# A change to a kernel

A Trainium2 kernel in raw Bass. Each change is traced through the code before it is run; then its result is given, and at the end why.

## The inputs

From the reference program:

~~~python
D_MODEL = 1024
BATCH = 1
SEQ = 2048
DEPTH = 1
D_MIX = D_MODEL
POOL_WINDOWS = (2, 4, 8, 16)
N_POOL_GROUPS = len(POOL_WINDOWS)
POOL_WIDTH = D_MIX // 4
POOL_GROUP = POOL_WIDTH // N_POOL_GROUPS
DIFF_WIDTH = D_MIX // 2
DIFF_HEAD_DIM = 64
DIFF_HEADS = DIFF_WIDTH // (2 * DIFF_HEAD_DIM)
SB_WIDTH = D_MIX - POOL_WIDTH - DIFF_WIDTH
SB_HEAD_DIM = 64
SB_HEADS = SB_WIDTH // SB_HEAD_DIM
D_IN = POOL_WIDTH + 3 * DIFF_WIDTH + 3 * SB_WIDTH
D_FF = -(-(8 * D_MODEL) // (3 * 256)) * 256
Q_BLOCK = 128
EPS = 1e-6
_first_inputs = first_inputs
_narrow_inputs = first_inputs
CHUNK = 128
MIX_WIDTH = D_MODEL
GMLP_WIDTH = MIX_WIDTH // 2
GMLP_GROUP_DIM = 128
N_GMLP_GROUPS = GMLP_WIDTH // GMLP_GROUP_DIM
RET_WIDTH = MIX_WIDTH - GMLP_WIDTH
RET_HEAD_DIM = 128
N_RET_HEADS = RET_WIDTH // RET_HEAD_DIM
ROPE_THETA = 10000.0
PROJ_SIZES = [GMLP_WIDTH, GMLP_WIDTH, GMLP_WIDTH, RET_WIDTH, RET_WIDTH, RET_WIDTH, RET_WIDTH]
PROJ_WIDTH = sum(PROJ_SIZES)
def setup_inputs(seed=0):
    out = dict(first_inputs(seed))
    for name, value in second_inputs(seed + 1).items():
        if name != "x":
            out[name + "_2"] = value
    return out
def setup_inputs(seed=0):
    import zlib
    import numpy as np
    out = dict(_drawn_inputs(seed))
    spreads = {}
    factors = {'lam_q1': 8.0, 'g_pre_2': 2.8, 'ret_gn_g_2': 2.67}
    for name, (base, spread) in spreads.items():
        noise = np.random.default_rng([zlib.crc32(name.encode()), seed]).standard_normal(out[name].shape)
        drawn = base * np.exp(spread * noise) if base else spread * noise
        out[name] = __import__('jax').numpy.asarray(drawn.astype(out[name].dtype))
    for name, factor in factors.items():
        out[name] = (out[name] * factor).astype(out[name].dtype)
    return out
~~~

## The kernel

This version passes the check below. Parts that the changes do not touch are left out, as marked.

~~~python
import itertools
import math
from collections import deque
from contextlib import ExitStack
import numpy as np
import concourse.bass as bass
from concourse import mybir
F32 = mybir.dt.float32
FR = mybir.dt.float32r
I32 = mybir.dt.int32
BF = mybir.dt.bfloat16
ACT = mybir.ActivationFunctionType
ALU = mybir.AluOpType
AX = mybir.AxisListType.X
S = 2048
D = 1024
CT = 512
NC = S // CT
# ... lines 19 to 88 left out
class Ring:
    def __init__(self, n, held=()):
        self.held = [()] * n
        self.n = 0
        for i, h in enumerate(held):
            self.held[i] = tuple(h)
    def take(self, *freed):
        i = self.n % len(self.held)
        self.n += 1
        before, self.held[i] = self.held[i], freed
        return i, before
    def skip(self, n):
        self.n += n
    def all_held(self):
        return tuple(e for h in self.held for e in h)
def blocks_in():
    return [("u", 0, 0)] + [("q", 256 + 256 * i, i) for i in range(2)] + [("k", 768 + 256 * i, i) for i in range(2)] \
        + [("v", 1280 + 256 * i, i) for i in range(2)] + [("q", 1792, 2), ("k", 2048, 2), ("v", 2304, 2)]
def ffn_order():
    order = [("g", 0), ("u", 0)]
    for g in range(1, NG):
        order += [("g", g), ("d", g - 1), ("u", g)]
    return order + [("d", NG - 1)]
def mix_units():
    units = []
    for p in range(2):
        a, c = 2 * p, 2 * p + 1
        units.append(("g", p, [[(128 * a, 128), (512 + 128 * a, 128)], [(128 * c, 128), (512 + 128 * c, 128)], [(1024 + 256 * p, 256)]]))
    for h in range(4):
        o = 1536 + 128 * h
        units.append(("r", h, [[(o, 128), (o + 512, 128)], [(o + 1024, 128), (o + 1536, 128)]]))
    return [units[0], units[2], units[1], units[3], units[4], units[5]]
def blocks_chunk():
    r = [("w_out", "cols", [(256 * i, 256)]) for i in range(4)]
    for kind, g in ffn_order():
        r.append(("w_down", "rows", 256 * g) if kind == "d" else ("w_gate" if kind == "g" else "w_up", "cols", [(256 * g, 256)]))
    r += [("w_in_2", "cols", q) for unit in mix_units() for q in unit[2]]
    return r + [("w_out_2", "cols", [(256 * i, 256)]) for i in range(4)]
def softmax_cost(c, w):
    return (5.0 if c == 0 else 3.5) + 3.5 * w / 512
def sticks_cost(c, w):
    return (3.0 if c == 0 else 2.5) + 2.1 * w / 512
def attention_cost(c):
    widths = [CT if kb < c else 128 * qt + 128 for qt in range(4) for kb in range(c + 1)]
    return sum(4 * softmax_cost(c, w) + 4 * sticks_cost(c, w) for w in widths) + 20
def order_of_work():
    steps = []
    do = steps.append
    blocks = [("w_in", "cols", [(c0, 256)]) for _ in range(NC) for _, c0, _ in blocks_in()] + NC * blocks_chunk()
    wt = {"split": 0, "loaded": 0, "used": 0}
    wslot = [(), ()]
    proj_done, att_done = set(), set()
    pool_stored, att_stored = {}, {c: [] for c in range(NC)}
    kv_first = {}
    def rstd(stream, key, n, c0, width, after, src="ss"):
        do(("rstd", key, n, c0, width, tuple(after), src, tuple(used_rstd[stream])))
        del used_rstd[stream][:]
    used_rstd = {"proj": [], "att": []}
    def projections():
        bank = Ring(4)
        staged = Ring(4)
        mm = {"n": 0}
        late = []
        puts = []
        def put_later(step):
            if puts:
                do(puts.pop(0))
            if step:
                puts.append(step)
        def unit():
            mm["n"] += 1
            return mm["n"] - 1
        def flush(held=0):
            while late:
                late.pop(0)(held)
        def load_half():
            n = wt["loaded"]
            if n < 2 * len(blocks):
                do(("load_w", n, blocks[n // 2]))
                wt["loaded"] += 1
        def split_half():
            n = wt["split"]
            if n < 2 * len(blocks) and n // 2 <= wt["used"]:
                do(("split_w", n, wslot[(n // 2) % 2]))
                wt["split"] += 1
                load_half()
        def next_weights(ahead=True):
            w = wt["used"]
            while wt["split"] < 2 * w + 2:
                split_half()
            wt["used"] += 1
# ... lines 180 to 187 stand in the diff
                evs = None
                if evr:
                    evs = [evr.take(("xh", rd, g, k), ("xl", rd, g, k)) for k in (2 * kp, 2 * kp + 1)]
                do(("turn_x", rd, g, (2 * kp, 2 * kp + 1), b, before, made, kind, free, evs))
        def norm_scale(nm, c, g, engines, after=()):
            rstd("proj", (nm, c, g), 2, 2 * g, 1024, [("sq", nm, c, t) for t in (2 * g, 2 * g + 1)])
            for t in (2 * g, 2 * g + 1):
                do(("scale", nm, c, t, engines[t], (("rstd", nm, c, g),) + tuple(after)))
                used_rstd["proj"].append(("xs", nm, c, t))
        def scaled(nm, c, g):
            return tuple(("xs", nm, c, t) for t in (2 * g, 2 * g + 1))
        def f_block(w, rd, first, done):
            banks = []
            for f in range(2):
                u = unit()
                b, before = bank.take(done("frees", f, u, None))
                banks.append((u, b))
                if first:
                    do(("gemm_f", u, w, f, 0, range(8), b, before, rd))
                    yield 2.9
                else:
                    do(("gemm_f", u, w, f, None, range(4), b, before, rd))
                    yield 2.8
                    do(("gemm_f", u, w, f, None, range(4, 8), b, (), rd))
                    done("do", f, u, b)
                    if f == 0:
                        split_half()
                    yield 2.8
            if first:
                flush(2)
                split_half()
                for f, (u, b) in enumerate(banks):
                    do(("gemm_f", u, w, f, 1, range(8), b, (), rd))
# ... lines 221 to 227 stand in the diff
                for w, done in zip(ws, dones):
                    u = unit()
# ... lines 230 to 235 stand in the diff
                            done("do", g, u, b)
                            if g or len(ws) == 1:
                                split_half()
                        yield 2.9
        def gw_steps():
            for g in range(4):
                do(("load_gw", g, (("zero", 1),) if g == 0 else (("gws", g - 1), ("gwm", g - 1))))
                for _ in range(4):
                    yield
                b, before = bank.take(("gwm", g))
                do(("make_gw", g, b, before))
                yield
        def ada_steps():
            for na in range(26):
                if na < 24:
                    do(("load_ada", na // 3, na % 3, na))
                if na >= 2:
                    do(("ada", (na - 2) // 3, (na - 2) % 3, na - 2))
                yield
                yield
            b, before = bank.take(("modc",))
            do(("ada_cols", b, before))
            bb = [bank.take(("gpa", n)) for n in range(2)]
            do(("ada_rows", bb))
            kv_first[1] = (("gp", 1), ("gpm", 1))
            kv_first[2] = kv_first[3] = (("gp", 1), ("gpm", 1), ("modc",))
            yield
        do(("start",))
        for t in range(4):
            do(("load_x", "n1", 0, t, ()))
            if t < 2:
                do(("constants_first", t))
        for _ in range(3):
            load_half()
        do(("load_constants",))
        big_free = {0: (), 1: ()}
        ada = itertools.chain(ada_steps(), gw_steps())
        us_all = (("zero", 1),)
        for g in range(2):
            for t in (2 * g, 2 * g + 1):
                do(("square", "n1", 0, t, "xh", "xs", t, (("x", "n1", 0, t),)))
            norm_scale("n1", 0, g, MIXED)
        for c in range(NC):
            rd = ("n1", c)
            turn_round(rd, 0, scaled("n1", c, 0), "n1", big_free[0])
            late.append(lambda held, c=c, rd=rd, free=big_free[1]: turn_round(rd, 1, scaled("n1", c, 1), "n1", free, None, held))
            for nblk, (kind, c0, idx) in enumerate(blocks_in()):
                w = next_weights()
                if kind == "v":
                    def done(what, g, u, b):
                        if what == "frees":
                            return ("ql", u)
                        s, before = staged.take(("qst", u))
                        do(("store_v", c, u, b, s, before, 2 * idx, g))
                        put_later(("put_v", c, u, s, 2 * idx, g))
                    for cost in t_block([w], rd, [done]):
                        if nblk >= 1 and (c, nblk) >= (0, 4):
                            next(ada, None)
                        yield cost
                    us = mm["n"] - 2, mm["n"] - 1
                else:
                    def done(what, f, u, b):
                        nonlocal us_all
                        if what == "frees":
                            return ("uc", u) if kind == "u" else ("ql", u)
                        s, before = staged.take(("ust" if kind == "u" else "qst", u))
                        if kind == "u":
                            do(("store_u", c, u, b, s, before, f))
                            put_later(("put_u", c, u, s, f))
                            us_all = us_all + (("ust", u),)
                        else:
                            do(("store_qk", c, u, kind, b, s, before, 2 * idx + f))
                            put_later(("put_qk", c, u, kind, s, 2 * idx + f))
                    for cost in f_block(w, rd, nblk == 0, done):
                        if nblk >= 1 and (c, nblk) >= (0, 4):
                            next(ada, None)
                        yield cost
                if nblk == 0 and c == 0:
                    do(("constants",))
                if nblk == 1:
                    do(("pool_load", c, us_all, scaled("n1", c, 0) + scaled("n1", c, 1)))
                elif nblk in (2, 3):
                    do(("pool_sums", c, nblk - 2))
                elif nblk == 4:
                    for f in range(2):
                        b, before = bank.take(("po", c, f))
                        do(("pool_mix", c, f, b, before))
                elif nblk == 5:
                    do(("pool_store", c))
                    pool_stored[c] = (("pst", c),)
                    for t in range(4):
                        do(("load_x", "n1" if c < 3 else "y", (c + 1) % NC, t, (("pst", c), ("pm", c, 1))))
                elif nblk in (7, 8) and c < 3:
                    g = nblk - 7
                    for t in (2 * g, 2 * g + 1):
                        do(("square", "n1", c + 1, t, "xh", "xs", t, (("x", "n1", c + 1, t), ("xp", rd, 1, 7))))
                    norm_scale("n1", c + 1, g, MIXED)
            put_later(None)
            big_free = {0: (("mm", us[0]),), 1: (("mm", us[1]),)}
            proj_done.add(c)
            yield 0
        qk_staged = staged.all_held()
        y_free = {0: (("xp", ("n1", 3), 1, 7),), 1: (("xp", ("n1", 3), 1, 7),)}
        def load_y(c, g):
            do(("load_y", c, g, pool_stored[c] + tuple(att_stored[c]) + y_free[g]))
        gb_free = qk_staged
        rows_free = (("gps",),)
        yield "att", 0
        for g in range(2):
# ... lines 345 to 351 stand in the diff
                def done(what, g, u, b):
                    if what == "frees":
                        return ("res", u)
                    do(("add_out", c, u, b, g, 256 * i))
                    if i == 3:
                        for t in (2 * g, 2 * g + 1):
                            do(("square", "n2", c, t, "xh", "xs", t, (("res", u), ("xp", rd, g, 7))))
                        norm_scale("n2", c, g, MIXED)
# ... lines 360 to 368 stand in the diff
            gates = {s: (("xp", rd2, 1, 7),) for s in range(4)}
            made = {}
            for kind, g in ffn_order():
                w = next_weights()
                if kind == "g":
                    held = []
                    def done(what, f, u, b):
                        if what == "frees":
                            return ("sg", u)
                        held.append((u, b))
                        if f:
                            s = 2 * (g % 2)
                            do(("gate", c, held, s, gates[s] + gates[s + 1]))
                    yield from f_block(w, rd2, g == 0, done)
                elif kind == "u":
                    made[g] = ()
                    def done(what, f, u, b):
                        if what == "frees":
                            return ("up", u)
                        s = 2 * (g % 2) + f
                        do(("up", c, u, b, s, f, held[f][0], at_free))
                        gates[s] = (("ah", u), ("al", u))
                        made[g] += (("ah", u), ("al", u))
                    yield from f_block(w, rd2, False, done)
                    if g == NG - 1:
                        big_free = {0: (("mm", mm["n"] - 1),), 1: (("mm", mm["n"] - 1),)}
                else:
                    if g == NG - 2:
                        do(("load_row", "final_norm_g", c, rows_free))
                    ev_free = gb_free
                    for t in range(4):
                        for n in range(2):
                            u = unit()
                            b, before = bank.take(("res", u))
                            do(("gemm_d", u, w, t, n, b, before, made[g]))
                            do(("add_out", c, u, b, t, 512 * n, 512))
                            yield 1.4
                        if t == 1:
                            split_half()
                        if g == NG - 1:
                            free = tuple(e for h in gates.values() for e in h)
                            do(("weigh_row", c, t, (("res", u),) + free))
                            do(("square", "fin", c, t, "xh", "junk", t, (("res", u),) + junk_last))
                            do(("square", "pre", c, t, "xs", "junk", 4 + t, (("yw", c, t), ("sq", "fin", c, t))))
                            junk_last = (("sq", "pre", c, t),)
                            if t % 2:
                                gg = t // 2
                                do(("rstd_pair", c, gg, tuple(used_rstd["proj"])))
                                used_rstd["proj"] = []
                                for s in (t - 1, t):
                                    do(("scale", "pre", c, s, MIXED[s], (("rstd", "pre", c, gg),)))
                                    used_rstd["proj"].append(("xs", "pre", c, s))
                    at_free = (("mm", u),)
                    wslot[w % 2] = (("mm", u),)
            at_last = at_free
            evr = Ring(8, [ev_free] * 8)
            rd = ("pre", c)
            turn_round(rd, 0, scaled("pre", c, 0), "pre", big_free[0], evr)
            late.append(lambda held, rd=rd, free=big_free[1], evr=evr: turn_round(rd, 1, scaled("pre", c, 1), "pre", free, evr, held))
            for t in range(4):
                do(("final_norm", c, t))
                used_rstd["proj"].append(("fn", c, t))
            rows_free = (("fn", c, 3),)
            do(("load_tables", c, at_last + gb_free + junk_last))
            pb_held = [(("xp", rd, 0, 7),)] * 2 + [(("xp", rd, 1, 7),)] * 2
            pbn = 0
            small = Ring(12)
            all4 = bank
            bank = Ring(2, all4.held[0:2])
            turns, keys = Ring(1, all4.held[2:3]), Ring(1, all4.held[3:4])
            small_first = None
            yb_after = None
            ystores = []
            grow = Ring(2)
            pending = deque()
            tmp_after = ()
            def run():
                pending.popleft()()
            def take_small(*freed):
                i, before = small.take(*freed)
# ... lines 449 to 520 left out
            for kind, idx, req in mix_units():
                bufs, last = [], []
# ... lines 523 to 525 left out
                def taken(i):
# ... lines 527 to 529 left out
                    buf_after = pb_held[buf]
                    pb_held[buf] = None
                    bufs.append(buf)
                    last.append(None)
                    def done(what, g, u, b):
                        if what == "frees":
                            return ("pc", u)
                        do(("take_p", u, b, buf, g, buf_after))
                        last[i] = u
                    return done
                groups = [[0, 1]] + [[i] for i in range(2, len(req))] if not nun else [[i] for i in range(len(req))]
                for blk in groups:
                    ws, dones = [], []
                    for i in blk:
                        ws.append(next_weights(len(blk) == 1))
                        dones.append(taken(i))
                        pbn += 1
                    for cost in t_block(ws, rd, dones):
                        if small_first is None and count >= 4:
                            small_first = yb_after = evr.all_held() + gb_free
                        count += 1
                        want = nsteps * count // total
                        while nsteps - len(pending) < want:
                            run()
                        if not nun and count == 4:
                            do(("angles", c, at_last))
                        if not nun and count == 8:
                            do(("rotary_tables", c))
                            tmp_after = (("cs", c),)
                        yield cost
                while pending:
                    run()
                toks = [(("pc", u),) for u in last]
                pending.extend(gmlp_steps(idx, bufs, toks) if kind == "g" else ret_steps(idx, bufs, toks))
                nun += 1
            big_free = {0: (("mm", mm["n"] - 2),), 1: (("mm", mm["n"] - 1),)}
            rd = ("y2", c)
            yfr = tuple(pb_held[2]) + tuple(pb_held[3])
            do(("load_y2", c, 0, tuple(ystores) + yfr))
            def turn_y2(i, kp):
                b, before = bank.take(("xh", rd, i, 2 * kp + 1), ("xl", rd, i, 2 * kp), ("xl", rd, i, 2 * kp + 1))
                do(("turn_x", rd, i, (2 * kp, 2 * kp + 1), b, before, (("y2", c, i),), "y2", big_free[i], None))
            while pending:
                run()
                yield 0.6
                if len(pending) in (5, 4, 3):
                    turn_y2(0, 5 - len(pending))
                if len(pending) == 2:
                    b, before = bank.take(("xh", rd, 0, 6), ("xl", rd, 0, 6))
                    do(("turn_x", rd, 0, (6,), b, before, (("y2", c, 0),), "y2", big_free[0], None))
                    do(("load_y2", c, 1, (("xp", rd, 0, 6),)))
            for kp in range(3):
                turn_y2(1, kp)
            b, before = bank.take(("xh", rd, 1, 6), ("xl", rd, 1, 6))
            do(("turn_x", rd, 1, (6,), b, before, (("y2", c, 1),), "y2", big_free[1], None))
            for i in range(2):
                b, before = bank.take(("xh", rd, i, 7), ("xl", rd, i, 7))
                do(("turn_x", rd, i, (7,), b, before, (("ry", c, 3),), "y2b", big_free[i], None))
            y_free = {0: (("ry", c, 3),), 1: (("xp", rd, 1, 6),)}
            if c < NC - 1:
                yield "att", c + 1
                for g in range(2):
                    load_y(c + 1, g)
            do(("load_row", "gp", c, rows_free))
            bank = Ring(4, bank.held + turns.held + keys.held)
            o_free = small.all_held() + (("xp", rd, 1, 7), ("ry", c, 3)) + tuple(ystores)
            def out_taken(i):
                def done(what, g, u, b):
                    if what == "frees":
                        return ("oc", u)
                    do(("take_o", c, u, b, g, 256 * i, o_free))
                    if i == 3:
                        for t in (2 * g, 2 * g + 1):
                            do(("square", "out", c, t, "o", "junk", t, (("oc", u),)))
                        rstd("proj", ("out", c, g), 2, 2 * g, 1024, [("sq", "out", c, s) for s in (2 * g, 2 * g + 1)])
                        for s in (2 * g, 2 * g + 1):
                            do(("finish", c, s, g))
                            used_rstd["proj"].append(("fy", c, s))
                            if c < NC - 1:
                                do(("load_x", "y", c + 1, s, (("fz", c, s),)))
# ... lines 610 to 617 stand in the diff
        sring, tring, oring = Ring(2), Ring(1), Ring(1)
        pch = Ring(10)
        pt = Ring(2)
        ob_after = [(), ()]
        heads = [(c, j) for c in range(NC) for j in range(6)]
        tiles = [(c, j, qt) for c, j in heads for qt in range(4)]
        blocks_kv = [(c, j, kb) for c, j in heads for kb in (range(c + 1) if j < 4 else range(c, -1, -1))]
        loaded = {"k": 0, "v": 0, "q": 0}
        released = {"k": [], "v": [], "q": []}
        kslot, vslot, qslot = {}, {}, {}
        order = {"k": (kslot, blocks_kv, 4), "v": (vslot, blocks_kv, 4), "q": (qslot, tiles, 3)}
        xid = 0
        def load_ahead():
            more = True
            while more:
                more = False
                for what in "kqv":
                    slots, uses, n = order[what]
                    i = loaded[what]
                    if i >= len(uses) or uses[i][0] not in proj_done:
                        continue
                    if i >= n:
                        if i - n >= len(released[what]):
                            continue
                        after = (released[what][i - n],)
                    else:
                        after = kv_first[i] if what != "q" and i else ()
                    slots[uses[i]] = i % n
                    do(("load_" + what,) + uses[i] + (i % n, after))
                    loaded[what] += 1
                    more = True
        def finish_head(c, j):
            n = 4 if j < 4 else 8
            do(("head_square", c, j, ("o2", c, j, 3), tuple(used_rstd["att"])))
            ob_after[j % 2] = (("yst", c, j),)
            att_stored[c].append(("yst", c, j))
            def scale():
                do(("head_scale", c, j))
                used_rstd["att"].append(("fm", c, j))
            in_halves(1, lambda: rstd("att", ("hd", c, j), n, 8, 512 // n, [("hq", c, j)]))
            in_halves(2, scale)
        soon = deque()
        def in_halves(n, fn, first=False):
            while len(soon) < n:
                soon.append([])
            soon[n - 1].insert(0 if first else len(soon[n - 1]), fn)
        def half(cost):
            yield cost
            for fn in (soon.popleft() if soon else ()):
                fn()
        def step(kind, *a):
            return lambda: do((kind,) + a)
        def scores(c, x, r):
            b, before = sring.take(("ex", x["x"], r) if x["j"] < 4 else ("sz", x["x"], r))
            do(("scores", c, x["x"], r, x["j"], x["qt"], x["kb"], x["w"], kslot[c, x["j"], x["kb"]],
                qslot[c, x["j"], x["qt"]], b, before))
            if r:
                if x["qt"] == 3:
                    released["k"].append(("sc", x["x"], r))
                if x["last"]:
                    released["q"].append(("sc", x["x"], r))
                load_ahead()
            return b
        def weigh(c, x, r, en):
            o_before = ()
            if x["first"] and r == 0:
                _, o_before = oring.take(("o2", c, x["j"], x["qt"]))
            do(("pv", c, x["x"], r, x["j"], x["qt"], x["kb"], x["w"], x["s"], vslot[c, x["j"], x["kb"]], en, x["first"],
                x["last"], o_before))
            if r == 128 // en - 1:
                if x["qt"] == 3:
                    released["v"].append(("pv", x["x"], r))
                    load_ahead()
                if x["last"]:
                    (take_out(c, x, r, en) if c == 0 else in_halves(1, lambda: take_out(c, x, r, en), True))
        def take_out(c, x, r, en):
            do(("take_out", c, x["x"], r, x["j"], x["qt"], en, ob_after[x["j"] % 2]))
            if x["qt"] == 3:
                in_halves(1, lambda: finish_head(c, x["j"]))
        def turn(x, r, src, made):
            b, bbefore = tring.take(("tl", x["x"], r))
            x["s"], sbefore = pt.take(("pv", x["x"], r))
            do(("turn_p", x["x"], r, x["w"], src, made, bbefore))
            do(("split_p", x["x"], r, x["w"], x["s"], sbefore))
        yield "proj", 0
        load_ahead()
        yield 8.0
        m_after = {m: () for m in range(4)}
        for c in range(NC):
            yield "proj", c
# ... lines 708 to 711 left out
            def soft_exp(x, r):
# ... lines 713 to 716 left out
                if r and x["last"]:
                    do(("soft_factors", c, x["g"], m, nc, x["x"]))
                    in_halves(1, step("soft_finish", c, x["g"], m, nc))
            def combine(x):
                do(("combine", x["x"], c, x["g"], x["g"] % 4, x["kb"], x["w"], x["p"]))
                if x["last"]:
                    m_after[x["g"] % 4] = (("cmb", x["x"]),)
            for j in range(4):
                for qt in range(4):
                    for kb in range(nc):
                        x = dict(j=j, qt=qt, g=4 * j + qt, kb=kb, w=CT if kb < c else 128 * qt + 128, first=kb == 0,
                                 last=kb == c, x=xid, p=[], b=[])
                        xid += 1
                        m = x["g"] % 4
                        for r in range(2):
                            x["b"].append(scores(c, x, r))
                            do(("soft_max", x["x"], r, m, x["kb"], x["w"], x["b"][r], x["last"], m_after[m]))
# ... lines 734 to 739 left out
                            yield from half(softmax_cost(c, x["w"]) / 2)
            while any(soon):
                yield from half(0.8)
            aslot, cslot = Ring(7, pch.held[:7]), Ring(3, pch.held[7:])
# ... lines 744 to 751 left out
            for j in (4, 5):
                for qt in range(4):
                    for kb in range(nc)[::-1]:
                        for r in range(2):
                            x = dict(j=j, qt=qt, kb=kb, w=CT if kb < c else 128 * qt + 128, first=kb == c, last=kb == 0, x=xid, r=r)
# ... lines 757 to 763 left out
                            for _ in range(2):
                                yield from half(sticks_cost(c, x["w"]) / 2)
                        xid += 1
            while any(soon):
                yield from half(0.8)
            pch = Ring(10, aslot.held + cslot.held)
# ... lines 770 to 773 left out
    rate = sum(attention_cost(c) for c in range(NC)) / (3 * 112 + 3 * 625 - 95)
# ... lines 775 to 801 left out
def build(nc, I, const, out, scr):
    with ExitStack() as ctx:
# ... lines 804 to 922 left out
        def scale_col(kind, k):
            if kind == "y":
                return PSC[:, k:k + 1] if k < 2 else DGC if k < 6 else SGC
            return {"n1": G1C, "n2": G2C}[kind][:, k:k + 1]
# ... lines 927 to 929 left out
        def tensor_program(pe):
            on = Waits(pe, sig)
            def product(o, Ah, Al, Bh, Bl, first, last):
                pe.matmul(o, Ah, Bh, start=first, stop=False)
                pe.matmul(o, Ah, Bl, start=False, stop=False)
                return pe.matmul(o, Al, Bh, start=False, stop=last)
# ... lines 936 to 962 left out
            def gemm_d(u, w, t, n, b, before, made):
                for e in before + made:
# ... lines 965 to 971 left out
            def turn_x(rd, g, ks, b, before, made, kind, free, evs):
                for e in before + made:
# ... lines 974 to 1004 left out
            def turn_p(x, r, w, p, made, bbefore):
                on.wait_ge(*made)
# ... lines 1007 to 1012 left out
            def pv(c, x, r, j, qt, kb, w, s, vs, en, first, last, o_before):
# ... lines 1014 to 1022 left out
                for i in range(w // 128):
                    pe.matmul(o, hi[:, 128 * i:128 * i + 128], vv[:, i, :, e0:e0 + en], start=first and i == 0 and r == 0,
                              stop=False, skip_group_check=True)
                    m = pe.matmul(o[:, 0:en], lo[:, 128 * i:128 * i + 128], vv[:, i, 0, e0:e0 + en], start=False,
                                  stop=last and i == w // 128 - 1, skip_group_check=True)
# ... lines 1028 to 1065 left out
            def ret_scores(c, h, i, bufs, sm, s, b, before, made):
                for e in before + made:
# ... lines 1068 to 1094 left out
        def scalar_program(act):
# ... lines 1096 to 1141 left out
            def turn_x(rd, g, ks, b, before, made, kind, free, evs):
                for e in free:
# ... lines 1144 to 1225 left out
            def head_square(c, j, made, used):
                n = 4 if j < 4 else 8
                en = 512 // n
                on.wait_ge(*made)
# ... lines 1230 to 1238 left out
            def gate(c, held, s, before):
                for f, (u, b) in enumerate(held):
# ... lines 1241 to 1266 left out
            def gmlp_norm(c, g, gi, B, G, row, made):
                if gi:
                    return
                for e in made:
# ... lines 1271 to 1300 left out
        def vector_program(dve):
# ... lines 1302 to 1366 left out
            def turn_x(rd, g, ks, b, before, made, kind, free, evs):
# ... lines 1368 to 1403 left out
            def pool_load(c, u_stored, free):
                for e in free:
# ... lines 1406 to 1440 left out
            def soft_max(x, r, m, kb, w, b, last, m_after):
                on.wait_ge("sc", x, r)
                nm, _, _ = norm_cols(m, 4 * r + kb, 1)
                if last:
# ... lines 1445 to 1571 left out
            def angles(c, free):
                on.wait_ge("r2l", c)
                for e in free:
# ... lines 1575 to 1595 left out
            def stats4(tag, c, g, cols, made):
                for e in made:
# ... lines 1598 to 1603 left out
            def gmlp_stats(c, g, B, made):
                stats4("gmlp", c, g, lambda i: pbv(B)[:, i, 128:256], made)
            def ret_stats(c, h, bufs):
                stats4("ret", c, h, lambda i: pbv(bufs[0])[:, i, 0:128], (("rc", c, h, 3),))
            def gmlp_norm(c, g, gi, B, G, row, made):
# ... lines 1609 to 1646 left out
            def ret_scores(c, h, i, bufs, sm, s, b, before, made):
# ... lines 1648 to 1690 left out
        def gpsimd_program(pool):
# ... lines 1692 to 1696 left out
            def turn_x(rd, g, ks, b, before, made, kind, free, evs):
# ... lines 1698 to 1738 left out
        def sync_program(sp):
# ... lines 1740 to 1785 left out
            def pool_load(c, u_stored, free):
# ... lines 1787 to 1791 left out
                for e in u_stored + free:
# ... lines 1793 to 1865 left out
            def store_yu(c, made, c0):
                on.wait_ge(*made)
# ... lines 1868 to 1910 left out
def kernel(**inputs):
    import concourse.bacc as bacc
    from concourse.bass_utils import run_bass_kernel_spmd
# ... lines 1914 to 1923 left out
    for name, shape in (("QS", [6, 16, 64, 2, 2, 128]), ("KS", [6, NC, 128, 2, CT]), ("VS", [6, NC, 128, 4, 2, 128]),
# ... lines 1925 to 1929 left out
~~~

## The check

Each version is built for the chip and then run in the instruction-level simulator with its race detector on. The run must end, and the outputs must be finite and agree with the reference within bounds. A version can fail by a data race, a semaphore race, a deadlock, NaN or inf, wrong values, a read of memory that it has not written, or a refusal by the build. The simulator fills memory that was never written with NaN and refuses most reads of bytes that still belong to an earlier tile.

## Change 1, to the kernel above

~~~diff
--- before.py
+++ after.py
@@ -180,8 +180,8 @@
             if ahead:
                 split_half()
             return w
-        def turn_round(rd, g, made, kind, free, evr=None, held=0):
-            for kp in range(4):
+        def turn_round(rd, g, made, kind, free, evr=None, held=0, kps=range(4)):
+            for kp in kps:
                 if kp == 2:
                     bank.skip(held)
                 b, before = bank.take(("xh", rd, g, 2 * kp + 1), ("xl", rd, g, 2 * kp), ("xl", rd, g, 2 * kp + 1))
@@ -221,7 +221,7 @@
                     done("do", f, u, b)
                     yield 2.9
             wslot[w % 2] = (("mm", banks[1][0]),)
-        def t_block(ws, rd, dones):
+        def t_block(ws, rd, dones, ahead=None):
             for g in range(2):
                 if g:
                     flush()
@@ -230,6 +230,8 @@
                     b, before = bank.take(done("frees", g, u, None))
                     for v in range(2):
                         do(("gemm_t", u, w, g, v, b, before if v == 0 else (), rd))
+                        if ahead and g and w == ws[-1]:
+                            ahead(range(3) if v == 0 else (3,))
                         if v:
                             if g:
                                 wslot[w % 2] = (("mm", u),)
@@ -345,7 +347,8 @@
             load_y(0, g)
         for c in range(NC):
             rd = ("y", c)
-            turn_round(rd, 0, (("y", c, 0),), "y", big_free[0])
+            if c == 0:
+                turn_round(rd, 0, (("y", c, 0),), "y", big_free[0])
             late.append(lambda held, rd=rd, free=big_free[1]: turn_round(rd, 1, (("y", c, 1),), "y", free, None, held))
             rd2 = ("n2", c)
             def added(i):
@@ -360,9 +363,8 @@
                         big_free[g] = (("mm", u),)
                 return done
             yield from t_block([next_weights(False), next_weights(False)], rd, [added(0), added(1)])
-            for i in (2, 3):
-                yield from t_block([next_weights()], rd, [added(i)])
-            turn_round(rd2, 0, scaled("n2", c, 0), "n2", big_free[0])
+            yield from t_block([next_weights(False), next_weights(False)], rd, [added(2), added(3)],
+                               lambda kps: turn_round(rd2, 0, scaled("n2", c, 0), "n2", big_free[0], kps=kps))
             late.append(lambda held, free=big_free[1]: turn_round(rd2, 1, scaled("n2", c, 1), "n2", free, None, held))
             junk_last = gb_free
             at_free = gb_free
@@ -610,8 +612,8 @@
                         big_free[g] = (("mm", u),)
                 return done
             yield from t_block([next_weights(False), next_weights(False)], rd, [out_taken(0), out_taken(1)])
-            for i in (2, 3):
-                yield from t_block([next_weights()], rd, [out_taken(i)])
+            ahead = (lambda kps: turn_round(("y", c + 1), 0, (("y", c + 1, 0),), "y", big_free[0], kps=kps)) if c < NC - 1 else None
+            yield from t_block([next_weights(False), next_weights(False)], rd, [out_taken(2), out_taken(3)], ahead)
             rows_free = (("fy", c, 3),)
             gb_free = tuple(("out", c, t) for t in range(4)) + (("sq", "out", c, 3),)
     def attention():
~~~

### Trace

1. The diff, hunk by hunk.
 - `turn_round` gains `kps=range(4)`. It still takes one PSUM bank from `bank` per `kp` and issues one `turn_x`.
 - `t_block` gains `ahead=None`.
 - Inside `for v in range(2)`, right after `do(("gemm_t", ...))` and ahead of `if v:`, the last weight block of `g == 1` calls `ahead(range(3))` for v=0 and `ahead((3,))` for v=1.
 - The round-0 turn of `("y", c)` is issued at the top only for c == 0.
 - Columns 2 and 3 of w_out become one paired `t_block` with `next_weights(False)` twice, and the turn of `rd2` group 0 moves into `ahead`.
 - The same is done for w_out_2, with the turn of `("y", c + 1)` moved into `ahead` for c < 3.

2. Weight slots. Let the four w_out blocks be W..W+3 (W even for illustration). The first pair uses slots 0 and 1. In g=1, after block W, `wslot[0] = (("mm", u),)`, and `split_half()` handles half 2(W+2): `n // 2 = W+2 <= used = W+2` holds, and it waits on `wslot[0]`. After block W+1 the second half of W+2 is split into slot 0, already free. The second pair: `next_weights(False)` for W+2 finds both halves split. For W+3, `while wt["split"] < 2 * w + 2` splits both halves into slot 1 after `wslot[1]`, the mm of W+1. The gate is `W+3 <= used = W+3`. No slot is overwritten early. Loads advance one per split as before, so staging order is unchanged. After the pair, the following block's halves are split in the g=1 calls. This count holds.

3. Is the SBUF half for the turned activations free when `ahead` runs? The lambda reads `big_free[0]` when called. The context shows `big_free[g] = (("mm", u),)` inside `done`, and the column-3 block issues after column 2 within each g. So at g=1 `big_free[0]` names the last g=0 matmul, of column 3. The Trainium skill's TensorE page states that matmuls complete in program order, so column 2's g=0 reads are covered as well. That g=1 matmuls read only half 1 rests on `gemm_t`, whose body is left out, but the older late rounds already separate `big_free[0]` from `big_free[1]`. For group 1, `late.append(... free=big_free[1] ...)` is evaluated after the block, with the g=1 mm. Closed.

4. Is the data for the turn made? For n2, `norm_scale("n2", c, 0, ...)` is issued in the column-3 `done` at g=0, so `scaled("n2", c, 0)` names steps already in the list. For y of c+1, `load_y(c + 1, g)` is issued for both groups before `load_row "gp"`, ahead of the out blocks. The name `("y", c + 1)` matches `rd = ("y", c)` in the next trip. The next trip skips its own turn for c > 0, and c=3 passes `None`, so each round 0 is issued exactly once. Closed.

5. Late queue. The y group-1 round is appended at the top and flushed at g=1 of the first pair (`if g: flush()`), before its g=1 matmuls. In the second pair `late` is empty, so `flush` adds nothing.

6. PSUM banks, c=0, second pair. `bank` is `Ring(4)`. Call the next slot at g=1 `s`, with u2 and u3 the two units.
 - column 2: takes s, leaving `("res", u2)` as its freeing event; v=0, v=1, then `done` issues `add_out` for u2.
 - column 3: takes s+1, leaving `("res", u3)`; `gemm_t` v=0 issues.
 - `ahead(range(3))`: kp=0 takes s+2, kp=1 takes s+3, kp=2 takes s+4 = s. Slot s is held by `("res", u2)`, and that `add_out` is already in the list. Good. `bank.skip(held)` has held=0.
 - `gemm_t` v=1 issues into s+1.
 - `ahead((3,))`: kp=3 takes s+5 = s+1. Its `before` is `("res", u3)`.
 
 Is the `add_out` of u3 already in the list at this point? The call stands above `if v:`, and `done("do", g, u, b)` stands below it. So the order of steps is: gemm_t(u3, v=1), turn_x(kp=3) waiting on `("res", u3)`, then add_out(u3).

7. Does that order matter across engines? On TensorE it does not by itself: `turn_x` does `for e in before + made` and waits for `("res", u3)`, with the matmuls of u3 already issued. The other side is the evacuation. `turn_x` also has a body in `scalar_program`, `vector_program` and `gpsimd_program`. The bank's freeing events are `("xh", rd, g, 7)`, `("xl", rd, g, 6)` and `("xl", rd, g, 7)`. Only ScalarE and VectorE can copy the transposed values out of PSUM, since the Trainium skill's PSUM page says GpSimd cannot access it. Those copies must wait for the transposes of k=6 and 7, which are the `xp` events.

8. Where does `add_out` run? Its body is left out. It reads PSUM bank s+1, so it is on VectorE or ScalarE. The skill's PSUM page says those queues are strict FIFO, so a step waiting at the head holds what is behind it. If the engine that runs `add_out(u3)` also waits in its earlier `turn_x(kp=3)` for the transposes, the circle is:
 - TensorE turn_x(kp=3) waits for `("res", u3)`;
 - `("res", u3)` comes from add_out(u3), behind the evacuation of turn_x(kp=3) on that engine;
 - that evacuation waits for TensorE's transposes of kp=3.
 Timing cannot break it: every member waits for another member of the circle.

9. Could it be avoided? One way is for all evacuations of k=6,7 to be on the other engine only. But both `scalar_program` and `vector_program` define `turn_x`, with `xh` and `xl` halves made separately. The scalar body waits for `free`, so it writes the turned buffer. The vector body's lines are left out; the residual risk lies there. The other way is a fifth bank, and the ring has four.

10. Were the old orders free of this? Earlier, `turn_round(rd2, 0, ...)` stood after the whole `t_block`, so `add_out` for every held bank preceded each turn. In `f_block`, the call `flush(2)` skips the two open banks at kp=2. The new call has held=0 and skips none, so the open bank s+1 is handed out.

11. The other site. In the w_out_2 pair for c=0..2, `bank = Ring(4, bank.held + turns.held + keys.held)` is again 2+1+1 = 4 slots. The same six takes occur: kp=3 reuses column 3's bank, held by `("oc", u)`, while `take_o` is issued afterwards. It repeats the fault, but the n2 site at c=0 comes sooner.

12. Other hazards. If the wait did not block, a transpose could overwrite sums before being read, but `before` names `("res", u3)`, so the data is guarded and the outcome is a stall. No new operand or shape appears, and no new allocation is made.

13. Weighing. Weight slots, buffer freeing and data readiness close. The bank count does not: kp=3 needs the bank whose reader is issued after it on an in-order engine. That is certain on every schedule, given that the engine of `add_out` takes part in the evacuation, and it is met in the second w_out pair of c=0. The forecast is that the machine stops with TensorE waiting for `("res", u3)`.

Verdict before the run: it deadlocks (chance of passing: 8 in 100).

### Result

The version deadlocked.

~~~text
DeadlockException: Deadlock detected!
simulate(): machine quiescent with 38 timeline(s) still parked — deadlock:
  core 0 I-28843: parked on SemWait { wait: SyncWait { sync_type: semaphore, id: 100, ant_name: Some("x_turned"), wait_mode: sem_ge_imm, wait_value: Some(44), wait_reg: None }, receive_overhead_ns: 8 }
  core 0 I-36572: parked on SemWait { wait: SyncWait { sync_type: semaphore, id: 112, ant_name: Some("x_hi"), wait_mode: sem_ge_imm, wait_value: Some(88), wait_reg: None }, receive_overhead_ns: 7 }
  core 0 I-4360: parked on SemWait { wait: SyncWait { sync_type: semaphore, id: 150, ant_name: Some("residual"), wait_mode: sem_ge_imm, wait_value: Some(8), wait_reg: None }, receive_overhead_ns: 29 }
[cut]
~~~

## Trying a fix

Steps 6 to 8 found it. `residual` 8 is the `add_out` of c=0, column 3, g=1; `x_turned` 44 is 32+8+4, the kp=3 turn; `x_hi` 88 likely follows. A repair must list `done` before kp=3; moving the call in `t_block` mends both sites.

~~~diff
--- before.py
+++ after.py
@@ -231,10 +231,12 @@
                     for v in range(2):
                         do(("gemm_t", u, w, g, v, b, before if v == 0 else (), rd))
-                        if ahead and g and w == ws[-1]:
-                            ahead(range(3) if v == 0 else (3,))
+                        if ahead and g and w == ws[-1] and v == 0:
+                            ahead(range(3))
                         if v:
                             if g:
                                 wslot[w % 2] = (("mm", u),)
                             done("do", g, u, b)
+                            if ahead and g and w == ws[-1]:
+                                ahead((3,))
                             if g or len(ws) == 1:
                                 split_half()
~~~

The reader of column 3's bank is now listed before kp=3 reuses it, so TensorE's wait names earlier work; kp=2 reuses column 2's bank, already read. Bank takes keep their order and count, and the first three turns stay between the two matmul halves. The squares, scales and `finish` steps now precede kp=3 but need no later transpose. A fault in the left-out bodies, hidden behind the stop at c=0, remains the main risk; passing is likely. Chance of passing: 84 in 100.

The patched version passed the check.

The run confirms that listing `done` before kp=3 ends the stall; the patched version was not run on a chip. It cures the fault. It gives up only listing kp=3 ahead of column 3's evacuation; kp=0 to 2 keep their place. "A repair must list `done` before kp=3" says too much: the turns could also step over the banks of columns 2 and 3, as `flush(2)` makes them step over the two open banks in `f_block`. Then kp=2 and kp=3 would reuse the banks of kp=0 and kp=1, whose evacuations are listed before them. That repair was not run. "kp=2 reuses column 2's bank, already read" is true of the listing only: TensorE still waits for that `add_out`. The messages name no engine and the bodies are left out, so that `x_hi` 88 stands in the circle is inferred; its value, twice 44, fits one count for each transposed k.

## Why change 1 failed

The rule is that a step which waits for a bank must be issued after the step that frees it, wherever an in-order engine would run the freeing step behind a part of the waiting step that needs the transposes held up by that wait. It comes from the code's issue order, together with the PSUM page, which calls the ScalarE and VectorE queues strict FIFO. Before the change, `turn_round` stood after the whole `t_block`, so every evacuation was already issued. A chip would hang too, since each wait of the circle needs work that stands behind another of its waits.

The trace in hindsight. The forecast was right, by the right cause. Step 6 decided it, with steps 7 and 8 closing the circle; these hold.

Steps 8 and 9 rested on the left-out bodies of `add_out` and `turn_x`. The deadlock, and the pass after only the kp=3 call was moved, bear out that the evacuation stood in the way. Step 9 is wrong to leave only two ways out: with four banks, skipping the banks of columns 2 and 3, as step 10 describes for the two open ones in `f_block`, would also avoid the circle. The weight slots of step 2 and the use of `gemm_t` halves in step 3 are supported by the pass in the simulator.

The second site, in step 11, was never reached in the failing form, so its stall was not seen. The patched version closes it as well, because both sites share the repaired `t_block`.

To carry over. When work is hoisted into a loop that shares a ring of banks, count the takes and check that the step freeing each reused bank is issued before the step that waits for it, wherever an in-order engine could hold the freeing step behind work that depends on that wait. If it is not, move the waiting step or make it skip the open banks.
